# A change to a kernel

A Trainium2 kernel in raw Bass. Each change is traced through the code before it is run; then its result is given, and at the end why.

## The inputs

From the reference program:

~~~python
D_MODEL = 1024
BATCH = 1
SEQ = 512
DEPTH = 1
SSD_EXPAND = 2
D_SSD = SSD_EXPAND * D_MODEL
SSD_HEADDIM = 64
SSD_HEADS = D_SSD // SSD_HEADDIM
SSD_GROUPS = 8
SSD_STATE = 128
SSD_CONV = 4
SSD_CHUNK = 128
D_XBC = D_SSD + 2 * SSD_GROUPS * SSD_STATE
POOL_WINDOWS = (2, 4, 8, 16)
POOL_GROUPS = len(POOL_WINDOWS)
D_POOL = D_MODEL
POOL_GDIM = D_POOL // POOL_GROUPS
N_BRANCHES = 2
SPLIT_OFFSETS = (D_SSD, D_SSD + D_XBC, D_SSD + D_XBC + SSD_HEADS, D_SSD + D_XBC + SSD_HEADS + D_POOL)
D_IN_PROJ = D_SSD + D_XBC + SSD_HEADS + D_POOL + N_BRANCHES * D_MODEL
N_EXPERTS = 64
TOP_K = 8
N_EXPERT_GROUPS = 8
EXPERTS_PER_GROUP = N_EXPERTS // N_EXPERT_GROUPS
TOPK_GROUPS = 4
D_EXPERT = 256
D_SHARED = 256
ROUTED_SCALE = 2.5
MOE_BLOCK = 128
N_ADA = 6
EPS = 1e-6
DEPTH_2 = 2
N_A = DEPTH_2 // 2
N_B = DEPTH_2 - N_A
PLE_DIM = 256
RWKV_HEAD = 64
RWKV_HEADS = D_MODEL // RWKV_HEAD
DECAY_LORA = 64
ICLR_LORA = 64
GN_EPS = 64e-5
DIFF_HEAD = 64
ROPE_DIMS = DIFF_HEAD // 4
def setup_inputs(seed=0):
    out = dict(first_inputs(seed))
    for name, value in second_inputs(seed + 1).items():
        if name != "x":
            out[name + "_2"] = value
    return out
def setup_inputs(seed=0):
    import zlib
    import numpy as np
    out = dict(_drawn_inputs(seed))
    spreads = {}
    factors = {'D_skip': 3.647,
     'ssd_norm_g': 2.738,
     'pool_scale': 2.736,
     'norm_post_2': 3.162,
     'a_lnx_g_2': 3.975,
     'a_lnx_b_2': 2.958,
     'kv_norm_2': 3.965,
     'b_subln_2': 7.096,
     'ple_norm_2': 3.332}
    for name, (base, spread) in spreads.items():
        noise = np.random.default_rng([zlib.crc32(name.encode()), seed]).standard_normal(out[name].shape)
        drawn = base * np.exp(spread * noise) if base else spread * noise
        out[name] = jnp.asarray(drawn.astype(out[name].dtype))
    for name, factor in factors.items():
        out[name] = (out[name] * factor).astype(out[name].dtype)
    return out
~~~

## The kernel

This version passes the check below. Parts that the changes do not touch are left out, as marked.

~~~python
import numpy as np
import concourse.bass as bass
from concourse import mybir
F32 = mybir.dt.float32
I32 = mybir.dt.int32
ALU = mybir.AluOpType
ACT = mybir.ActivationFunctionType
AX = mybir.AxisListType
ds = bass.ds
P, T, D, KD, NT = 128, 512, 1024, 8, 4
HEAD = 64
E_ALL, F_E = 64, 256
# ... lines 13 to 17 left out
class Signal:
    def __init__(self, nc, book, name, by=1, first=0):
        self.sem, self.book, self.name, self.by, self.n = nc.alloc_semaphore(name), book, name, by, 0
        self.known = book.setdefault(name, {})
        self.named = {}
    def tick(self, *key):
        self.n += self.by
        if key:
            assert key not in self.named, (self.name, key)
            self.named[key] = self.n
        return self.sem, self.by
    def at(self, *key):
        if key not in self.named and key not in self.known:
            self.book.setdefault("unknown", set()).add((self.name, key))
        return self.sem, self.named.get(key, self.known.get(key, 1))
    def now(self):
        return self.sem, self.n
    def all(self):
        return self.sem, self.known.get("all", 1)
# ... lines 37 to 40 left out
class Steps:
    def __init__(self, K, name):
        make = lambda e: K.new_signal(f"{name}_{e}", 1)
        self.pe, self.act, self.dve, self.pool = make("products"), make("activations"), make("vectors"), make("pool")
FIRST = 4096
class Turns(Signal):
    first = FIRST
    def at(self, key, i):
        return self.sem, self.first + self.named.get((key,), self.known.get((key,), self.by)) + i * self.known.get("all", self.by)
    def now(self, i):
        return self.sem, self.first + self.n + i * self.known.get("all", self.by)
class TurnSteps:
    def __init__(self, K):
        self.pe, self.act, self.dve = K.new_turns("turn_products", 1), K.new_turns("turn_activations", 1), K.new_turns("turn_vectors", 1)
SPANS = ((0, 128), (0, 96), (96, 128), (0, 64), (64, 128), (0, 32), (32, 64))
def const_table():
    parts, cols = [], {}
    def put(name, a):
        a = np.asarray(a, np.float32)
        cols[name] = (sum(x.shape[1] for x in parts), a.shape[1])
# ... lines 61 to 63 left out
    wide = np.ones((P, 1))
    put("ident", r == c)
    put("ones", np.ones((P, P)))
    first = sum(x.shape[1] for x in parts)
# ... lines 68 to 108 left out
    return np.concatenate(parts, axis=1), cols, first, small
# ... lines 110 to 117 left out
class Weights:
    N = 6
    def __init__(self, K):
        self.K, self.next = K, 0
        self.slots = [K.sb(f"weights{n}", [P, 2048]) for n in range(self.N)]
        self.arrived = [K.new_signal(f"weights{n}_arrived") for n in range(self.N)]
        self.last = K.book.setdefault("weights_last", {})
    def take(self, n):
        self.next += n
        return self.next - n
    def tile(self, i, rows, cols):
        return self.slots[i % self.N][:, 0:rows * cols].rearrange("p (k n) -> p k n", n=cols)
    def tick(self, i):
# ... lines 131 to 139 stand in the diff
class Kernel:
    def __init__(self, nc, book):
        self.nc, self.book, self.signals = nc, book, []
        self.psum = nc.alloc_psum_tensor("psum_all", [P, 8, 512], F32)
        self.held = [None] * 8
        self.W = Weights(self)
        self.consts = self.sb("const_cols", [P, CONST_SMALL])
        self.vec = self.sb("vector_cols", [P, VEC_COLS])
        self.h = self.sb("h", [P, KD, T])
        self.u = self.sb("u", [P, KD, T])
        self.sq_both = self.sb("sq", [P, 2 * T])
        self.sq = [self.sq_both[:, n * T:n * T + T] for n in range(2)]
        self.rstd = self.sb("rstd", [P, T])
        self.mod = self.sb("mod", [P, 48])
        self.c_act = self.sb("c_act", [P, KD])
        self.ada = [self.sb(f"ada_sums{n}", [P, 256]) for n in range(2)]
        self.stat = self.sb("stat", [P, 64])
        self.eps, self.logs, self.log_at = self.stat[:, 24:28], self.stat[:, 40:60], 0
        self.join_w2, self.join_gain = self.stat[:, 8:16], self.stat[:, 28:36]
        self.BIG = 28000
        self.big = self.sb("big", [P, self.BIG])
        self.big_at = 0
    def sb(self, name, shape, dt=F32):
        return self.nc.alloc_sbuf_tensor(name, shape, dt)
    def new_signal(self, name, by=16):
# ... lines 165 to 167 left out
    def new_turns(self, name, by=16, first=FIRST):
        s = Turns(self.nc, self.book, name, by)
        s.first = first
        if first:
            self.nc.sync.sem_inc(s.sem, first)
        self.signals.append(s)
        return s
    def carve(self, *shape):
        n = int(np.prod(shape))
        a = self.big[:, self.big_at:self.big_at + n]
        self.big_at += n
        assert self.big_at <= self.BIG, self.big_at
        if len(shape) == 2:
            return a.rearrange("p (a b) -> p a b", b=shape[1])
        if len(shape) == 3:
            return a.rearrange("p (a b c) -> p a b c", b=shape[1], c=shape[2])
        return a
# ... lines 185 to 187 left out
    def col(self, name, k=0, n=1):
        a = VEC_AT[name] + k
        return self.vec[:, a:a + n]
    def bank(self, b, signal, *key):
        if self.held[b] is not None:
            s, k = self.held[b]
            self.nc.tensor.wait_ge(*s.at(*k))
        self.held[b] = signal, key
        return self.psum[:, b, :]
def load(K, i, view):
    if i >= K.W.N:
        K.nc.sync.wait_ge(*K.W.gone(i))
    K.nc.sync.dma_start(K.W.slots[i % K.W.N][:, 0:view.shape[-1]], view).then_inc(*K.W.tick(i))
def two_tiles(K, i, rows, n):
    return K.W.slots[i % K.W.N][:, 0:2 * rows * n].rearrange("p (a k n) -> p a k n", a=2, k=rows)
def products(pe, out, terms):
    for n, (lhsT, rhs) in enumerate(terms):
        last = pe.matmul(out, lhsT, rhs, start=n == 0, stop=n == len(terms) - 1)
    return last
def column_terms(w, j, src, rows=KD):
    return [(w[:, k, j * P:(j + 1) * P], src[:, k, :]) for k in range(rows)]
def transposes(K, pairs):
    for out, a in pairs:
        last = K.nc.tensor.transpose(out, a, K.c("ident")[0:a.shape[0], 0:a.shape[0]])
    return last
def tile(a, t):
    return a[:, t * P:(t + 1) * P]
# ... lines 215 to 221 left out
def pe_added_sum(K, q, name, last):
    pe = K.nc.tensor
    K.bank(7, q.act, name, "ln")
    pe.wait_ge(*q.dve.at(name, "added", last))
# ... lines 226 to 237 left out
def act_square_added(K, q, name, k, src):
# ... lines 239 to 241 left out
    act.activation(K.sq[k % 2][:, :], src, ACT.Square, scale=D ** -0.5).then_inc(*q.act.tick(name, "square", k))
def act_square(K, q, name, k, src):
# ... lines 244 to 246 left out
    act.activation(K.sq[k % 2][:, :], src, ACT.Square, scale=D ** -0.5).then_inc(*q.act.tick(name, "square", k))
def act_rstd(K, q, name):
# ... lines 249 to 253 left out
    act.activation(K.rstd[:, :], K.psum[:, 7, :], ACT.Ln, bias=K.eps[:, 0:1]).then_inc(*q.act.tick(name, "ln"))
    act.wait_ge(*q.act.now())
    act.activation(K.rstd[:, :], K.rstd[:, :], ACT.Exp, scale=-0.5).then_inc(*q.act.tick(name, "rstd"))
# ... lines 257 to 273 left out
    K.eps_here = q.dve.at("eps")
    act_rstd(K, q, "mix")
def dve_ada(K, q, s, i, after=None):
    dve, acc, w = K.nc.vector, K.ada[s % 2], K.W.tile(i, KD, 256)
    if after is not None:
        dve.wait_ge(*after)
    dve.wait_ge(*K.W.here(i))
    dve.tensor_scalar(acc[:, :], w[:, 0, :], K.c_act[:, 0:1], None, ALU.mult).then_inc(*q.dve.tick())
    for k in range(1, KD):
        dve.wait_ge(*q.dve.now())
        dve.scalar_tensor_tensor(acc[:, :], w[:, k, :], K.c_act[:, k:k + 1], acc[:, :], ALU.mult, ALU.add) \
            .then_inc(*(q.dve.tick() if k < KD - 1 else K.W.left(i, q.dve)))
def pe_ada(K, q, s, i, col):
    pe, acc = K.nc.tensor, K.ada[s % 2]
    pe.wait_ge(*q.dve.at("w", i))
    pe.matmul(K.psum[:, 6, col:col + 1], acc[:, 0:P], K.c("ones")[:, 0:1], start=True, stop=True)
    pe.matmul(K.psum[:, 6, col + 1:col + 2], acc[:, P:2 * P], K.c("ones")[:, 0:1], start=True, stop=True) \
        .then_inc(*q.pe.tick("ada", s))
# ... lines 292 to 296 left out
        at = 32 * (k % 4)
        ins = pe.matmul(K.psum[at:at + 32, b, 0:256], K.c_act[:, k:k + 1].to_broadcast([P, 32]), w[:, k, :],
                        start=k < 4, stop=k >= 4)
# ... lines 300 to 305 left out
    dve.tensor_scalar(K.ada[s % 2][:, :], K.psum[:, 4 + s % 2, 0:256], 1.0 / 32, None, ALU.mult).then_inc(*q.dve.tick("rows", s))
# ... lines 307 to 310 left out
        ins = pe.matmul(K.psum[:, 6, 2 * s + half:2 * s + half + 1], acc[:, half * P:half * P + P], K.c("ones")[:, 0:1],
                        start=True, stop=True)
# ... lines 313 to 338 left out
    dve.tensor_tensor(K.mod[:, 0:16], K.psum[:, 6, 0:16], K.col("b_ada", 0, 16), ALU.add) \
# ... lines 340 to 358 left out
class Ssd:
    def __init__(self, K):
        self.y = K.carve(16, T)
        self.headq, self.cdb = K.carve(4, NT, 32), K.carve(NT, 32)
        self.Dsk = K.carve(32)
        self.pre = [K.carve(T + 3) for _ in range(2)]
        self.post = [K.carve(4, T) for _ in range(2)]
        self.zs = [K.carve(NT, 256) for _ in range(2)]
        self.xs_tok, self.xdt, self.xdec = K.carve(NT, 256), K.carve(NT, 256), K.carve(NT, 256)
        self.B_tok, self.CB, self.prev = K.carve(NT, P), K.carve(NT, P), K.carve(NT, 256)
        self.ss, self.nss = K.carve(NT), K.carve(NT)
        at = K.big_at
        self.W, self.cs_all = K.carve(4, NT, P), K.carve(4, T)
        self.ytok, self.t1 = K.carve(NT, 256), K.carve(NT, 256)
        self.rows = K.big[0:32, at:at + 12 * T].rearrange("p (a b) -> p a b", b=T)
        self.scan = self.CB.rearrange("p a b -> p (a b)")
# ... lines 375 to 383 left out
        ins = pe.matmul(K.psum[0:32, 4, :], wt[:, k, :], K.u[:, k, :], start=k == 0, stop=k == KD - 1)
# ... lines 385 to 415 left out
    A = K.stat[0:32, 18:19]
# ... lines 417 to 577 left out
def ssd_act(K, X, q, qd, it, w0):
    act, b, f = K.nc.scalar, it, it + 1
    merge = lambda a: a.rearrange("p a b -> p (a b)")
    if b >= 0:
# ... lines 582 to 588 left out
        act.activation(merge(X.B_tok), K.psum[:, 6, :], ACT.Copy).then_inc(*q.act.tick("btok", b))
# ... lines 590 to 604 left out
    if b >= 0:
        act.wait_ge(*q.dve.at("ss", b))
        act.activation(X.nss, X.ss, ACT.Ln, scale=1.0 / 256, bias=K.eps[:, 0:1]).then_inc(*q.act.tick())
        act.wait_ge(*q.act.now())
        act.activation(X.nss, X.nss, ACT.Exp, scale=-0.5).then_inc(*q.act.tick("rstd", b))
    if f < 8:
        zs = X.zs[f % 2]
        act_silu(K, X, q, f, 3)
        for i in range(2):
            act.wait_ge(*(q.pe.at("Z", f, 0) if i == 0 else q.pe.at("w", w0 + 3 * f + 2)))
# ... lines 615 to 621 left out
def dve_conv(K, X, q, g, j):
# ... lines 623 to 626 left out
    dve.tensor_scalar(post, pre[:, 0:T], w(0), K.col("conv_b", c), ALU.mult, ALU.add).then_inc(*q.dve.tick())
# ... lines 628 to 631 left out
def ssd_dve(K, X, q, it):
# ... lines 633 to 672 left out
    if b >= 0:
        merge = lambda a: a.rearrange("p a b -> p (a b)")
        for i in range(2):
            two = slice(2 * i, 2 * i + 2)
            dve.wait_ge(*q.pe.at("Y", b, i))
# ... lines 678 to 688 left out
        dve.tensor_tensor(X.ytok, X.ytok, X.t1, ALU.add).then_inc(*q.dve.tick())
        dve.wait_ge(*q.dve.now())
        dve.wait_ge(*q.act.at("z", b, 1))
        dve.tensor_tensor(X.ytok, X.ytok, X.zs[b % 2], ALU.mult).then_inc(*q.dve.tick())
        dve.wait_ge(*q.dve.now())
        dve.tensor_tensor(X.t1, X.ytok, X.ytok, ALU.mult).then_inc(*q.dve.tick())
        dve.wait_ge(*q.dve.now())
        dve.tensor_reduce(X.ss, X.t1, AX.X, ALU.add).then_inc(*q.dve.tick("ss", b))
        dve.wait_ge(*q.act.at("rstd", b))
        dve.tensor_tensor(X.ytok, X.ytok, X.nss.unsqueeze(2).to_broadcast([P, NT, 256]), ALU.mult) \
# ... lines 699 to 713 stand in the diff
        load(K, w0 + 2 * gi + 1, A["t_pool"][gi])
PROJECT_BANK, MIX_BANK = (2, 0, 4, 2), (6, 0, 4, 6)
def pool_project_pe(K, q, gi, w0):
    pe, w = K.nc.tensor, K.W.tile(w0 + 2 * gi, KD, 256)
    pe.wait_ge(*K.W.here(w0 + 2 * gi))
    for j in range(2):
        b = PROJECT_BANK[gi] + j
        K.bank(b, q.act, "x", gi, j)
        products(pe, K.psum[:, b, :], column_terms(w, j, K.u)) \
            .then_inc(*(q.pe.tick("x", gi, 0) if j == 0 else K.W.left(w0 + 2 * gi, q.pe)))
def pool_pe(K, X, q, w0):
    pe = K.nc.tensor
    pool_project_pe(K, q, 2, w0)
    pool_project_pe(K, q, 3, w0)
    for gi in range(4):
        w = K.W.tile(w0 + 2 * gi + 1, 2, 256)
        pe.wait_ge(*K.W.here(w0 + 2 * gi + 1))
        for j in range(2):
# ... lines 732 to 738 stand in the diff
    for s in (before.pe, before.act, before.dve):
        act.wait_ge(*s.all())
    for n, win in enumerate(X.WINDOWS):
        at = CONST_COLS[f"inv{win}"][0]
        act.dma_start(X.inv[n], A["shape_consts"][:, at:at + T]).then_inc(*K.inv_in.tick(n))
    def copy_x(gi):
        for j in range(2):
            if gi >= 2:
                act.wait_ge(*q.dve.at("pooled", gi - 2, j))
            act.wait_ge(*(q.pe.at("x", gi, 0) if j == 0 else q.pe.at("w", w0 + 2 * gi)))
            act.activation(X.xp[gi % 2][j][:, X.PAD:], K.psum[:, PROJECT_BANK[gi] + j, :], ACT.Copy) \
                .then_inc(*q.act.tick("x", gi, j))
    def scale_mixed(gi):
        for j in range(2):
            act.wait_ge(*(q.pe.at("mixed", gi, 0) if j == 0 else q.pe.at("w", w0 + 2 * gi + 1)))
            act.activation(X.mixed[:, 2 * gi + j, :], K.psum[:, MIX_BANK[gi] + j, :], ACT.Copy,
                           scale=K.col("pool_scale", 2 * gi + j)).then_inc(*q.act.tick("mixed", gi, j))
    for gi in range(4):
        copy_x(gi)
    for gi in range(4):
        scale_mixed(gi)
def pool_dve(K, X, q, before, w0):
    dve, PAD = K.nc.vector, X.PAD
    for s in (before.pe, before.act, before.dve):
        dve.wait_ge(*s.all())
    for a in X.xp[0] + X.xp[1] + X.sums:
        dve.memset(a[:, 0:PAD], 0.0).then_inc(*q.dve.tick())
    for gi, win in enumerate(X.WINDOWS):
        for j in range(2):
            x = X.xp[gi % 2][j]
            cur, step, n = x, 1, 0
            dve.wait_ge(*q.act.at("x", gi, j))
            while step < win:
                nxt = X.sums[n % 2]
                dve.wait_ge(*q.dve.now())
                dve.tensor_tensor(nxt[:, PAD:], cur[:, PAD:], cur[:, PAD - step:PAD - step + T], ALU.add) \
                    .then_inc(*q.dve.tick())
                cur, step, n = nxt, 2 * step, n + 1
            other = X.sums[n % 2]
            dve.wait_ge(*q.dve.now())
            if j == 0:
# ... lines 780 to 840 stand in the diff
def residual_pe(K, X, q, before, w0):
    pe = K.nc.tensor
    pe.wait_ge(*before.dve.at("merged", KD - 1))
    for j in range(KD):
        w = w0 + j // 2
        if j % 2 == 0:
            pe.wait_ge(*K.W.here(w))
        K.bank(j % 4, q.dve, "h", j)
        products(pe, K.psum[:, j % 4, :], column_terms(K.W.tile(w, KD, 256), j % 2, X.merged)) \
            .then_inc(*(q.pe.tick("out", j) if j % 2 == 0 else K.W.left(w, q.pe)))
    pe_added_sum(K, q, "ffn", KD - 2)
    pe_last_sum(K, q, "ffn", KD - 1)
def residual_dve(K, q, before, w0):
    dve = K.nc.vector
    dve.wait_ge(*before.dve.at("mod"))
# ... lines 856 to 861 left out
    K.nc.vector.wait_ge(*q.act.at("ffn", "rstd"))
# ... lines 863 to 882 left out
BLOCKS = list(blocks())
# ... lines 884 to 895 left out
class Moe:
    TURN, AHEAD, RING, LEAD = 12, 8, 12, 6
    def __init__(self, K):
# ... lines 899 to 906 left out
        self.count, self.extra, self.upto, self.base, self.hot, self.hot2, self.one = (K.carve(E_ALL) for _ in range(7))
        self.minus, self.num, self.gx, self.wx = K.carve(1), K.carve(8), K.carve(NT), K.carve(NT)
        self.key, self.better, self.swap, self.order = K.carve(2), K.carve(E_ALL), K.carve(E_ALL), K.carve(E_ALL)
# ... lines 910 to 918 left out
        last = K.carve(D)
# ... lines 920 to 923 left out
    def part(self, r, n, rows, cols):
        return self.ring[LOAD_OF[r, n] % self.RING][:, 0:rows * cols].rearrange("p (k n) -> p k n", n=cols)
# ... lines 926 to 931 left out
def moe_sp(K, A, X, q, w0):
# ... lines 933 to 936 left out
    for t in range(NT):
        sp.wait_ge(*q.act.at("row", t, 1))
        sp.dma_start(K.u_rows[t * P:(t + 1) * P, :], X.x_rows[t]).then_inc(*K.u_stored.tick(t))
# ... lines 940 to 955 left out
def router_pe(K, X, q, qu, w):
    pe, wt = K.nc.tensor, K.W.tile(w, KD, E_ALL)
    pe.wait_ge(*K.W.here(w))
# ... lines 959 to 961 left out
        ins = pe.matmul(K.psum[half(k % 2), 5, :], wt[:, k, :], K.u[:, k, :], start=k < 2, stop=k >= KD - 2)
# ... lines 963 to 966 left out
        ins = pe.matmul(K.psum[:, 4, t * E_ALL:(t + 1) * E_ALL], tile(K.sq[0], t), K.c("eye64"), start=True, stop=True)
# ... lines 968 to 983 left out
def router_dve(K, X, q, before):
    dve, G = K.nc.vector, 8
    ts, tt = dve.tensor_scalar, dve.tensor_tensor
# ... lines 987 to 1003 left out
    other = X.gs.unsqueeze(2).to_broadcast([P, NT, G, G])
    this = X.gs.unsqueeze(3).to_broadcast([P, NT, G, G])
# ... lines 1006 to 1021 left out
    wide = lambda a: merge(a).unsqueeze(2).to_broadcast([P, NT * G, 8])
# ... lines 1023 to 1082 left out
        ins = pe.matmul(K.psum[:, 5, t * E_ALL:(t + 1) * E_ALL], tile(X.chosenT, t), X.swap[e], start=True, stop=True)
    ins.then_inc(*q.pe.tick("mine"))
    for t in range(NT):
        ins = pe.matmul(K.psum[:, 6, t * E_ALL:(t + 1) * E_ALL], tile(X.scoreT, t), X.swap[e], start=True, stop=True)
# ... lines 1087 to 1105 left out
def places_dve(K, X, q):
    dve = K.nc.vector
    ts, tt = dve.tensor_scalar, dve.tensor_tensor
# ... lines 1109 to 1115 left out
def extra_places_dve(K, X, q):
    dve = K.nc.vector
    ts, tt = dve.tensor_scalar, dve.tensor_tensor
# ... lines 1119 to 1141 left out
def select_dve(K, X, q, b):
    dve, n, parts = K.nc.vector, b % 2, BLOCKS[b]
# ... lines 1144 to 1146 left out
    for i, (r, first, start, end) in enumerate(parts):
# ... lines 1148 to 1157 left out
def list_dve(K, X, q, b):
    dve, info, rows, parts = K.nc.vector, X.info[b % X.TURN], K.rows[b % X.TURN], BLOCKS[b]
# ... lines 1160 to 1162 left out
    dve.tensor_copy(info[:, 0:2 + len(parts)], K.psum[:, 7, 0:2 + len(parts)]).then_inc(*q.dve.tick("rows", b))
    dve.wait_ge(*q.dve.now())
    dve.scalar_tensor_tensor(info[:, 6:7], info[:, 1:2], X.minus, info[:, 0:1], ALU.mult, ALU.add).then_inc(*q.dve.tick())
    for i, (_, _, start, end) in enumerate(parts[1:]):
# ... lines 1167 to 1170 left out
        for i, (_, _, start, end) in enumerate(parts):
# ... lines 1172 to 1204 left out
    for r, _, start, end in BLOCKS[b]:
# ... lines 1206 to 1208 left out
    pe, xT, bank = K.nc.tensor, X.xT[b % 2], b % 2
# ... lines 1210 to 1212 left out
        for r, _, _, _ in BLOCKS[b]:
# ... lines 1214 to 1247 left out
    for r, _, _, _ in BLOCKS[b]:
# ... lines 1249 to 1276 left out
def add_pool(K, X, q, e):
    pool, y, rows, parts = K.nc.gpsimd, X.y[e % len(X.y)], K.rows[e % X.TURN], BLOCKS[e]
# ... lines 1279 to 1288 left out
    pool.indirect_dma_start(K.total_rows, bass.IndirectOffsetOnAxis(ap=rows[:, n:n + 1], axis=0), y, None,
                            bounds_check=T - 1, oob_is_err=False, compute_op=ALU.add).then_inc(*K.added.tick(e))
    for i in range(1, len(parts)):
        pool.wait_ge(*(K.added_other.now() if K.added_other.n else K.cleared.at("all_in")))
        pool.indirect_dma_start(K.other_rows, bass.IndirectOffsetOnAxis(ap=rows[:, 2 + i:3 + i], axis=0), y, None,
                                bounds_check=T - 1, oob_is_err=False, compute_op=ALU.add) \
# ... lines 1295 to 1297 left out
def moe_pe(K, X, q, qu, w0):
    pe = K.nc.tensor
    wg, wu, wd = K.W.tile(w0 + 1, KD, F_E), K.W.tile(w0 + 2, KD, F_E), K.W.tile(w0 + 3, 2, D)
# ... lines 1301 to 1418 left out
def extra_dve_choose(K, X, q, i):
    dve = K.nc.vector
    ts, tt = dve.tensor_scalar, dve.tensor_tensor
# ... lines 1422 to 1445 left out
    dve, info, rows = K.nc.vector, X.info[0], K.rows[0]
# ... lines 1447 to 1464 left out
def extra_pe(K, X, q, i):
    pe, x, xT, s = K.nc.tensor, X.x_rows[0], X.xT[0], K.W.slots
    tiles = lambda n, rows, cols: s[n][:, 0:rows * cols].rearrange("p (k n) -> p k n", n=cols)
# ... lines 1468 to 1485 left out
        ins = products(pe, K.psum[:, 2 + half, :],
                       [(X.hidT[0][:, j, :], tiles(2, 2, D)[:, j, half * 512:half * 512 + 512]) for j in range(2)])
# ... lines 1488 to 1499 left out
    pool, rows = K.nc.gpsimd, K.rows[0]
    pool.wait_ge(*q.dve.at("rows", i))
    pool.sem_inc(K.waits_alone, 1)
    pool.indirect_dma_start(X.x_rows[0], None, K.u_rows, bass.IndirectOffsetOnAxis(ap=rows[:, 0:1], axis=0)) \
# ... lines 1504 to 1508 left out
    pool.indirect_dma_start(K.total_rows, bass.IndirectOffsetOnAxis(ap=rows[:, 1:2], axis=0), X.y[0], None,
                            compute_op=ALU.add).then_inc(*K.turn_added.tick("added"))
# ... lines 1511 to 1550 left out
    pe, rows = K.nc.tensor, slice(32 * (k % 4), 32 * (k % 4) + 32)
# ... lines 1552 to 1621 left out
class Inputs:
    def __init__(self, K):
        first = K.carve(KD, T)
        self.out = [K.carve(T) for _ in range(4)]
        self.dx = K.carve(KD, T)
        second, third = K.carve(KD, T), K.carve(KD, T)
        self.mix = {R_: second, K_: third, W_: first, A_: second, V_: third, G_: first}
        self.small = K.carve(T)
# ... lines 1630 to 1645 left out
        ins = pe.matmul(K.psum[:, j % 4, :], K.W.tile(w, KD, 256)[:, k, j % 2 * P:(j % 2 + 1) * P], X.mix[c][:, k, :],
                        start=k == 0, stop=k == KD - 1)
# ... lines 1648 to 1657 left out
    for first in (0, 4):
# ... lines 1659 to 1722 left out
    at = CONST_COLS["scan64"][0]
# ... lines 1724 to 1734 left out
def inputs_dve(K, X, q, before, w0):
# ... lines 1736 to 1743 left out
    def mixed(c, k):
# ... lines 1745 to 1772 left out
class Pairs:
    def __init__(self, K):
# ... lines 1775 to 1779 left out
        K.big_at = GATE_COLS + STORE_COLS
        self.ins, self.gate = [K.carve(5, T) for _ in range(2)], [K.carve(T) for _ in range(2)]
        self.scan, self.one_minus = K.carve(T), K.carve(KD)
        self.L, self.Em, self.Ep, self.En, self.kk, self.kk2, self.rl, self.k2 = (K.carve(T) for _ in range(8))
        self.be, self.ka, self.TaT = K.carve(T), K.carve(T), K.carve(T)
# ... lines 1785 to 1792 left out
        self.M, self.MT, self.N, self.NT, self.X, self.O16, self.O32, self.ak = spare[0:8]
# ... lines 1794 to 1845 left out
    K.nc.tensor.wait_ge(*q.dve.at("be", p))
# ... lines 1847 to 1983 left out
    pe, rows = K.nc.tensor, half(c % 2)
# ... lines 1985 to 1992 left out
        ins = pe.matmul(K.psum[rows, 4 + h, HEAD:P], al_rh(X, p, c)[half(h), 1, :], X.St[half(h), :], start=True, stop=True)
# ... lines 1994 to 1997 left out
    pe, n, rows, t = K.nc.tensor, p % 2, half(c % 2), c // 2
# ... lines 1999 to 2006 left out
        ins = pe.matmul(K.psum[half(h), 6, 0:HEAD], X.kat[n][rows, 2 * t + h, :], X.vt[n][rows, 2 * t + h, :], start=False, stop=True)
# ... lines 2008 to 2253 left out
    act.activation(X.Ep, X.L, ACT.Exp, scale=-SLOW).then_inc(*q.act.tick("Ep", p))
# ... lines 2255 to 2262 left out
    act.activation(X.En, X.L, ACT.Exp, scale=SLOW).then_inc(*q.act.tick("En", p))
# ... lines 2264 to 2268 left out
    act.activation(X.Em, X.Em, ACT.Exp, scale=-SLOW).then_inc(*q.act.tick("Em", p))
# ... lines 2270 to 2282 left out
    act.activation(X.rl, X.rl, ACT.Exp, scale=-0.5).then_inc(*q.act.tick("length", p))
# ... lines 2284 to 2348 left out
def mask_dve(K, X, q, p, name, key, dst, mask, part=None):
    dve, b = K.nc.vector, MIDDLE_BANK[name]
    dve.wait_ge(*q.pe.at(name, p))
    if part is None:
        src = K.psum[:, b:b + 2, 0:NT * HEAD].rearrange("p h (t n) -> p h t n", n=HEAD)
    else:
        src = K.psum[:, b:b + 2, :].rearrange("p h (t n) -> p h t n", n=P)[:, :, :, HEAD * part:HEAD * (part + 1)]
# ... lines 2356 to 2681 left out
class After:
    def __init__(self, K):
        self.out = K.carve(KD, T)
        self.pT = K.carve(2, T)
        self.sig = [K.carve(T) for _ in range(2)]
class EarlyOut:
    def __init__(self, K, q, w0, src, row_ready, banks):
        self.K, self.q, self.w0, self.src, self.row_ready, self.banks, self.made = K, q, w0, src, row_ready, banks, 0
    def pe(self, here, n):
        K, pe, cols = self.K, self.K.nc.tensor, len(self.banks)
# ... lines 2692 to 2706 left out
    def bank(self, j):
        return self.banks[j] if j < len(self.banks) else j % min(len(self.banks), 4)
# ... lines 2709 to 2716 left out
def after_pe(K, X, q, early, w0, more):
    pe = K.nc.tensor
    early.rest_pe()
    for j in range(len(early.banks), KD):
# ... lines 2721 to 2724 left out
        products(pe, K.psum[:, b, :], column_terms(K.W.tile(w, KD, 256), j % 2, early.src)) \
# ... lines 2726 to 2808 left out
class Attention:
    def __init__(self, K):
        self.o = K.carve(KD, T)
        self.hk = K.carve(KD, T)
        self.cos, self.sin = K.carve(T), K.carve(T)
        self.lq, self.lam = K.carve(4, HEAD), K.carve(8)
        self.q, self.k, self.v, self.gate = ([K.carve(T) for _ in range(2)] for _ in range(4))
        self.turned, self.of, self.sq = K.carve(T), K.carve(T), K.carve(T)
        self.probs = [K.carve(T) for _ in range(4)]
        self.pT = [K.carve(T) for _ in range(2)]
        self.st = K.carve(4, 2, 4)
# ... lines 2820 to 2970 left out
def attention_act(K, A, X, q, s, w0):
# ... lines 2972 to 2999 left out
    if front:
        act.wait_ge(*q.pe.at("w", w0 + 2 * f + 1))
        act.activation(X.v[f % 2], K.psum[:, 7, :], ACT.Copy).then_inc(*q.act.tick("v", f))
# ... lines 3003 to 3032 left out
def head_norm_dve(K, X, q, h):
    dve = K.nc.vector
    dve.wait_ge(*q.act.at("o rstd", h))
# ... lines 3036 to 3063 left out
def attention_start_act(K, A, X, q, before):
    act = K.nc.scalar
    for s in (before.pe, before.act, before.dve):
        act.wait_ge(*s.all())
# ... lines 3068 to 3074 left out
def attention_start_dve(K, X, q, before):
    dve = K.nc.vector
    for s in (before.pe, before.act, before.dve):
        dve.wait_ge(*s.all())
    for dst, name, at in ((K.u, "norm_pre_2", KD), (X.hk, "kv_norm_2", 0)):
        for k in range(KD):
            dve.scalar_tensor_tensor(dst[:, k, :], K.h[:, k, :], K.col(name, at + k), K.rstd[:, :], ALU.mult, ALU.mult) \
                .then_inc(*q.dve.tick("hk" if dst is X.hk else "u", k))
# ... lines 3083 to 3088 left out
    dve.tensor_tensor(lam[:, 2:3], lam[:, 1:2], lam[:, 0:1], ALU.subtract).then_inc(*q.dve.tick())
    dve.wait_ge(*q.dve.now())
    dve.tensor_scalar(lam[:, 2:3], lam[:, 2:3], LAM_INIT, None, ALU.subtract).then_inc(*q.dve.tick())
    dve.tensor_scalar(lam[:, 3:4], K.col("b_subln_2"), 1.0 - LAM_INIT, None, ALU.mult).then_inc(*q.dve.tick())
    dve.wait_ge(*q.dve.now())
    dve.wait_ge(*K.rope_in.at(1))
def first_mixer(K, A):
    q0, qd, q1, q2, q3, q4 = (Steps(K, n) for n in "start decay ssd pool comb mixed".split())
# ... lines 3097 to 3101 left out
    K.nc.scalar.wait_ge(*q0.dve.at("mod"))
# ... lines 3103 to 3111 left out
    for it in range(-1, 8):
        ssd_pe(K, X, q1, it, w, q2, w_pool)
        ssd_act(K, X, q1, qd, it, w)
        ssd_dve(K, X, q1, it)
        if it < 0:
            decay_pe_late(K, X, qd)
            decay_dve_late(K, X, qd)
            K.nc.vector.wait_ge(*qd.dve.now())
    K.big_at = 16 * T
    Y = X.y
    X = Pooling(K)
    pool_sp(K, A, w_pool)
# ... lines 3124 to 3137 stand in the diff
def experts(K, A, before):
    q, qx = Steps(K, "moe"), TurnSteps(K)
    K.big_at = 0
    X, w = Moe(K), K.W.take(4)
    moe_sp(K, A, X, q, w)
    moe_pe(K, X, q, before, w)
    moe_act(K, A, X, q, before, w)
    moe_dve(K, X, q, before, w)
# ... lines 3146 to 3148 left out
    w_inputs = K.W.take(INPUT_LOADS)
# ... lines 3150 to 3154 left out
def recurrence(K, A, before, w):
# ... lines 3156 to 3167 left out
    K.nc.vector.tensor_scalar(X.one_minus, K.col("a_k_a_2", 0, KD), -1.0, 1.0, ALU.mult, ALU.add).then_inc(*qp.dve.tick("one minus"))
# ... lines 3169 to 3176 left out
    for s in (qp.pe, qp.act, qp.dve):
        K.nc.sync.wait_ge(*s.all())
# ... lines 3179 to 3205 left out
def build_program(nc, A, out, book):
# ... lines 3207 to 3224 left out
    K.u_rows = nc.dram_tensor("u_rows", [T, D], F32, kind="Internal").ap()
# ... lines 3226 to 3245 left out
def kernel(**inputs):
    import concourse.bacc as bacc
    from concourse.bass_utils import run_bass_kernel_spmd
    a32 = {name: np.asarray(value, np.float32) for name, value in inputs.items()}
    def tiles(w, cols):
        k, n = w.shape
        return w.reshape(k // P, P, n // cols, cols).transpose(2, 1, 0, 3).reshape(n // cols, P, -1)
    def pairs(w1, w2):
        return np.concatenate([tiles(w1, P), tiles(w2, P)], axis=2)
    def experts(gate, up, down):
        one = lambda a, b, c: np.concatenate([tiles(a, F_E)[0], tiles(b, F_E)[0], tiles(c, D)[0]], axis=1)
        return np.concatenate([one(*e) for e in zip(gate, up, down)])
    w_in = a32["w_in"][0]
    columns = []
    for name, n in VECTORS:
        a = a32[name].reshape(-1)
        columns.append(np.pad(a, (0, n * P - a.size)).reshape(n, P).T)
    by_channel = lambda a: a.reshape(T, -1, P).transpose(2, 1, 0)
    arrays = {
        "vectors": np.concatenate(columns, axis=1), "shape_consts": CONSTS, "x_t": by_channel(a32["x"][0]),
        "p_t": np.stack([by_channel(a32["p_2"][n, 0]) for n in range(2)]),
        "t_ada": tiles(a32["w_ada"][0], 256), "t_z": tiles(w_in[:, 0:2048], 256), "t_x": tiles(w_in[:, 2048:4096], 256),
# ... lines 3268 to 3274 stand in the diff
        "t_rkvg": np.concatenate([tiles(w, 256) for w in a32["a_w_in_2"][0]]),
        "t_small": np.concatenate([tiles(a32[n][0], HEAD) for n in ("a_w1_2", "a_a1_2")]),
        "t_a_out": tiles(a32["a_w_out_2"][0], 256), "t_b_out": tiles(a32["b_w_out_2"][0], 256),
        "t_ple": np.concatenate([tiles(w, D) for w in a32["ple_w_2"]]),
        "t_ple_gate": np.concatenate([tiles(w, 256) for w in a32["ple_gate_2"]]),
        "t_qg": pairs(a32["b_w_in_2"][0][:, 0:D], a32["b_w_in_2"][0][:, D:2 * D]),
        "t_kv": pairs(a32["kv_w_2"][:, 0:D], a32["kv_w_2"][:, D:2 * D]),
    }
    for name in ("D_skip", "router_bias", "a_w2_2", "a_a2_2", "b_lambda_2"):
        arrays[f"in_{name}"] = a32[name]
# ... lines 3285 to 3294 left out
~~~

## The check

Each version is built for the chip and then run in the instruction-level simulator with its race detector on. The run must end, and the outputs must be finite and agree with the reference within bounds. A version can fail by a data race, a semaphore race, a deadlock, NaN or inf, wrong values, a read of memory that it has not written, or a refusal by the build. The simulator fills memory that was never written with NaN and refuses most reads of bytes that still belong to an earlier tile.

## Change 1, to the kernel above

~~~diff
--- before.py
+++ after.py
@@ -131,9 +131,12 @@
         return self.arrived[i % self.N].tick(i)
     def here(self, i):
         return self.arrived[i % self.N].at(i)
-    def left(self, i, signal):
+    def left(self, i, signal, also=None):
         self.last[i] = signal.name
-        return signal.tick("w", i)
+        inc = signal.tick("w", i)
+        if also is not None:
+            self.last[also], signal.named["w", also] = signal.name, signal.n
+        return inc
     def gone(self, i):
         signal = next((s for s in self.K.signals if s.name == self.last.get(i - self.N)), self.arrived[0])
         return signal.at("w", i - self.N)
@@ -699,15 +702,102 @@
             .then_inc(*q.dve.tick("y", b))
     if f < 8:
         dve_conv(K, X, q, f, 3)
+HALF = T // 2
+class Rows:
+    def __init__(self, src, extra):
+        n = src.shape[1] // 2
+        self.a11, self.a21, self.a12, self.a22 = src[:, 0:n, 0:HALF], src[:, 0:n, HALF:T], src[:, n:2 * n, 0:HALF], src[:, n:2 * n, HALF:T]
+        self.s1, self.s2, self.s4 = extra
+        self.s3 = self.a21
+class Columns:
+    def __init__(self, b1, b2, extra):
+        n = b1.shape[1] // 2
+        self.b11, self.b21, self.b12, self.b22 = b1[:, 0:n, :], b1[:, n:2 * n, :], b2[:, 0:n, :], b2[:, n:2 * n, :]
+        self.t1, self.t2, self.t4 = (e.rearrange("p (k m) -> p k m", m=P) for e in extra)
+        self.t3 = self.b12
+def in_three(a, cols=None):
+    n = a.shape[1] // 3
+    parts = [a[:, i * n:(i + 1) * n] for i in range(3)]
+    return parts if cols is None else [x.rearrange("p (k t) -> p k t", t=cols) for x in parts]
+class Seven:
+    def __init__(self, K, banks):
+        self.banks = a, b, c = banks
+        self.r1 = K.psum[:, a, 0:HALF]
+        self.r4, self.r6 = K.psum[:, b, 0:HALF], K.psum[:, b, HALF:T]
+        self.r7, self.r5 = K.psum[:, c, 0:HALF], K.psum[:, c, HALF:T]
+def rows_dve(K, q, key, R, src_read=None):
+    dve, tt = K.nc.vector, K.nc.vector.tensor_tensor
+    tt(R.s1, R.a21, R.a22, ALU.add).then_inc(*q.dve.tick())
+    dve.wait_ge(*q.dve.now())
+    tt(R.s2, R.s1, R.a11, ALU.subtract).then_inc(*q.dve.tick())
+    dve.wait_ge(*q.dve.now())
+    tt(R.s4, R.a12, R.s2, ALU.subtract).then_inc(*q.dve.tick())
+    if src_read is not None:
+        dve.wait_ge(*src_read)
+    tt(R.s3, R.a11, R.a21, ALU.subtract).then_inc(*q.dve.tick("rows", key))
+def columns_dve(K, q, n, B):
+    tt = K.nc.vector.tensor_tensor
+    tt(B.t1, B.b12, B.b11, ALU.subtract).then_inc(*q.dve.tick())
+    K.nc.vector.wait_ge(*q.dve.now())
+    tt(B.t2, B.b22, B.t1, ALU.subtract).then_inc(*q.dve.tick())
+    tt(B.t3, B.b22, B.b12, ALU.subtract).then_inc(*q.dve.tick())
+    K.nc.vector.wait_ge(*q.dve.now())
+    tt(B.t4, B.b21, B.t2, ALU.subtract).then_inc(*q.dve.tick("columns", n))
+def part(pe, out, w, x, first=True):
+    n = w.shape[1]
+    for k in range(n):
+        ins = pe.matmul(out, w[:, k, :], x[:, k, :], start=first and k == 0, stop=k == n - 1, skip_group_check=not first)
+    return ins
+def seven_pe(K, q, n, R, rows_event, B, Z, r1_read):
+    pe = K.nc.tensor
+    K.bank(Z.banks[0], *r1_read)
+    part(pe, Z.r1, B.b11, R.a11).then_inc(*q.pe.tick("P1", n))
+    pe.wait_ge(*q.dve.at("columns", n))
+    K.bank(Z.banks[1], q.dve, "c21", n)
+    part(pe, Z.r4, B.t4, R.a22).then_inc(*q.pe.tick("P4", n))
+    pe.wait_ge(*rows_event)
+    K.bank(Z.banks[2], q.dve, "c12", n)
+    part(pe, Z.r7, B.t3, R.s3)
+    part(pe, Z.r5, B.t1, R.s1).then_inc(*q.pe.tick("P5", n))
+    part(pe, Z.r6, B.t2, R.s2).then_inc(*q.pe.tick("P6", n))
+    pe.wait_ge(*q.act.at("p1", n))
+    part(pe, Z.r1, B.b21, R.a12, False).then_inc(*q.pe.tick("P2", n))
+    pe.wait_ge(*q.act.at("p5", n))
+    return part(pe, Z.r5, B.b22, R.s4, False)
+def seven_act(K, X, q, n, Z, p1_read, p5_read):
+    act = K.nc.scalar
+    act.wait_ge(*q.pe.at("P1", n))
+    if p1_read is not None:
+        act.wait_ge(*p1_read)
+    act.activation(X.p1, Z.r1, ACT.Copy).then_inc(*q.act.tick("p1", n))
+    act.wait_ge(*q.pe.at("P5", n))
+    if p5_read is not None:
+        act.wait_ge(*p5_read)
+    act.activation(X.p5, Z.r5, ACT.Copy).then_inc(*q.act.tick("p5", n))
+def seven_dve(K, X, q, n, Z, done, c21, c22, c12):
+    dve, tt = K.nc.vector, K.nc.vector.tensor_tensor
+    dve.wait_ge(*q.act.at("p1", n))
+    dve.wait_ge(*q.pe.at("P6", n))
+    tt(c12, Z.r6, X.p1, ALU.add).then_inc(*q.dve.tick("g", n))
+    dve.wait_ge(*q.dve.now())
+    dve.wait_ge(*done)
+    tt(c22, Z.r7, c12, ALU.add).then_inc(*q.dve.tick())
+    dve.wait_ge(*q.dve.now())
+    tt(c21, Z.r4, c22, ALU.add).then_inc(*q.dve.tick("c21", n))
+    dve.wait_ge(*q.act.at("p5", n))
+    dve.wait_ge(*q.dve.now())
+    tt(c22, c22, X.p5, ALU.add).then_inc(*q.dve.tick("c22", n))
+    tt(c12, Z.r5, c12, ALU.add).then_inc(*q.dve.tick("c12", n))
 class Pooling:
     WINDOWS, PAD = (2, 4, 8, 16), 16
     def __init__(self, K):
+        self.mixed, self.work = K.carve(KD, T), K.carve(12 * T)
+        at = self.spare_at = K.big_at
         self.inv = [K.carve(T) for _ in range(4)]
         self.xp = [[K.carve(self.PAD + T) for _ in range(2)] for _ in range(2)]
         self.sums = [K.carve(self.PAD + T) for _ in range(2)]
-        self.pooled = [K.carve(2, T) for _ in range(2)]
-        self.mixed, self.merged = K.carve(KD, T), K.carve(KD, T)
-        self.gate = [[K.carve(T) for _ in range(2)] for _ in range(2)]
+        self.pooled = [K.carve(2, T) for _ in range(4)]
+        K.big_at = at
 def pool_sp(K, A, w0):
     for gi in range(4):
         load(K, w0 + 2 * gi, A["t_xp"][gi])
@@ -732,7 +822,7 @@
             b = MIX_BANK[gi] + j
             K.bank(b, q.act, "mixed", gi, j)
             pe.wait_ge(*q.dve.at("pooled", gi, 1))
-            products(pe, K.psum[:, b, :], column_terms(w, j, X.pooled[gi % 2], 2)) \
+            products(pe, K.psum[:, b, :], column_terms(w, j, X.pooled[gi], 2)) \
                 .then_inc(*(q.pe.tick("mixed", gi, 0) if j == 0 else K.W.left(w0 + 2 * gi + 1, q.pe)))
 def pool_act(K, A, X, q, before, w0):
     act = K.nc.scalar
@@ -780,61 +870,174 @@
                 dve.wait_ge(*K.inv_in.at(3))
             dve.tensor_tensor(other[:, PAD:], cur[:, PAD:], X.inv[gi], ALU.mult).then_inc(*q.dve.tick())
             dve.wait_ge(*q.dve.now())
-            if gi >= 2 and j == 0:
-                dve.wait_ge(*q.pe.at("w", w0 + 2 * gi - 3))
-            dve.tensor_tensor(X.pooled[gi % 2][:, j, :], other[:, PAD:], x[:, PAD:], ALU.subtract) \
+            dve.tensor_tensor(X.pooled[gi][:, j, :], other[:, PAD:], x[:, PAD:], ALU.subtract) \
                 .then_inc(*q.dve.tick("pooled", gi, j))
-def combine_sp(K, A, w0):
-    for j in range(KD):
-        w = w0 + 5 * j
-        load(K, w, A["t_gates"][j])
-        load(K, w + 1, A["t_br_ssd"][j])
-        load(K, w + 2, A["t_br_pool"][j])
-        for n in range(2):
-            load(K, w + 3 + n, A["t_ada"][8 + 2 * j + n])
-def combine_pe(K, Y, X, q, before, w0):
+class Combine:
+    OUTER, LOADS = 4, 36
+    def __init__(self, K, Y, X, w0):
+        self.K, self.w0 = K, w0
+        K.big_at = X.spare_at
+        even, odd = K.carve(4 * T), K.carve(6 * T)
+        self.merged = K.carve(KD, T)
+        self.gate = [[X.work[:, (8 + 2 * j + i) * T:(9 + 2 * j + i) * T] for i in range(2)] for j in range(2)]
+        self.wide = [[even[:, 0:2 * T], even[:, 2 * T:4 * T], K.sq_both[:, :]], in_three(odd)]
+        self.narrow = [in_three(a[:, 0:3 * T]) for a in (even, odd)]
+        self.y_rows = Rows(Y, in_three(X.work, HALF))
+        self.u_rows = Rows(K.u, (Y[:, 0:4, 0:HALF], Y[:, 4:8, 0:HALF], Y[:, 8:12, HALF:T]))
+        self.mixed_rows = Rows(X.mixed, in_three(X.work[:, 0:6 * T], HALF))
+        self.p1, self.p5 = K.rstd[:, 0:HALF], K.rstd[:, HALF:T]
+        self.pool_c21, self.pool_c22, self.pool_c12 = (K.sq_both[:, i * HALF:(i + 1) * HALF] for i in range(3))
+        self.sets = [Seven(K, (0, 1, 2)), Seven(K, (3, 4, 5))]
+    def loads_of(self, n):
+        if n < self.OUTER:
+            return [self.w0 + 4 * n, self.w0 + 4 * n + 1]
+        m = n - self.OUTER
+        return [self.w0 + 16 + 5 * (m // 3) + (0, 1, 4)[m % 3]]
+    def ada_of(self, s):
+        return self.w0 + 4 * (s // 2) + 2 + s % 2 if s < 8 else self.w0 + 16 + 5 * ((s - 8) // 2) + 2 + s % 2
+    def unit(self, n):
+        K, loads = self.K, self.loads_of(n)
+        if n < self.OUTER:
+            return Columns(K.W.tile(loads[0], 16, P), K.W.tile(loads[1], 16, P), self.wide[n % 2])
+        if (n - self.OUTER) % 3 == 2:
+            w = K.W.tile(loads[0], KD, 256)
+            return Columns(w[:, :, 0:P], w[:, :, P:2 * P], self.narrow[n % 2])
+        w = two_tiles(K, loads[0], KD, P)
+        return Columns(w[:, 0], w[:, 1], self.narrow[n % 2])
+    def done(self, q, n):
+        return q.pe.at("w", self.loads_of(n)[-1])
+def combine_sp(K, A, C):
+    for a in range(C.OUTER):
+        for i in range(2):
+            load(K, C.loads_of(a)[i], A["t_br_ssd"][2 * a + i])
+        for s in (2 * a, 2 * a + 1):
+            load(K, C.ada_of(s), A["t_ada"][8 + s])
+    for jj in range(4):
+        n = C.OUTER + 3 * jj
+        for i in range(2):
+            load(K, C.loads_of(n + i)[0], A["t_gates"][2 * jj + i])
+        for s in (8 + 2 * jj, 9 + 2 * jj):
+            load(K, C.ada_of(s), A["t_ada"][8 + s])
+        load(K, C.loads_of(n + 2)[0], A["t_br_pool"][jj])
+def combine_ssd_pe(K, C, q, a):
+    pe, (first, second) = K.nc.tensor, C.loads_of(a)
+    pe.wait_ge(*K.W.here(first))
+    pe.wait_ge(*K.W.here(second))
+    seven_pe(K, q, a, C.y_rows, q.dve.at("rows", "y"), C.unit(a), C.sets[a % 2], (q.act, "c11", a)).then_inc(*K.W.left(second, q.pe, first))
+def combine_unit_pe(K, C, q, n):
+    pe, (i,) = K.nc.tensor, C.loads_of(n)
+    pe.wait_ge(*K.W.here(i))
+    if (n - C.OUTER) % 3 == 2:
+        rows, key, r1_read = C.mixed_rows, "mixed", (q.dve, "pool", n)
+    else:
+        rows, key, r1_read = C.u_rows, "u", (q.act, "c11", n)
+    seven_pe(K, q, n, rows, q.dve.at("rows", key), C.unit(n), C.sets[n % 2], r1_read).then_inc(*K.W.left(i, q.pe))
+def combine_pe(K, C, q, before):
     pe = K.nc.tensor
     K.bank(6, q.dve, "mod")
-    for j in range(KD):
-        w = w0 + 5 * j
-        wg = two_tiles(K, w, KD, P)
-        for i in range(2):
-            pe.wait_ge(*K.W.here(w))
-            K.bank(i, q.act, "gate", j, i)
-            products(pe, K.psum[:, i, :], column_terms(wg[:, i], 0, K.u)) \
-                .then_inc(*(q.pe.tick("gate", j) if i == 0 else K.W.left(w, q.pe)))
-        if j == 0:
-            pe.wait_ge(*before.act.all())
-        pe.wait_ge(*K.W.here(w + 1))
-        K.bank(2, q.dve, "ssd", j)
-        products(pe, K.psum[:, 2, :], column_terms(K.W.tile(w + 1, 16, P), 0, Y, 16)).then_inc(*K.W.left(w + 1, q.pe))
-        pe.wait_ge(*K.W.here(w + 2))
-        K.bank(3, q.dve, "pool", j)
-        products(pe, K.psum[:, 3, :], column_terms(K.W.tile(w + 2, KD, P), 0, X.mixed)).then_inc(*K.W.left(w + 2, q.pe))
-        for n in range(2):
-            pe_ada(K, q, 8 + 2 * j + n, w + 3 + n, 2 * (2 * j + n))
-def combine_act(K, X, q, w0):
-    act = K.nc.scalar
-    for j in range(KD):
-        for i in range(2):
-            if j >= 2 and i == 0:
-                act.wait_ge(*q.dve.at("merged", j - 2))
-            act.wait_ge(*(q.pe.at("gate", j) if i == 0 else q.pe.at("w", w0 + 5 * j)))
-            act.activation(X.gate[j % 2][i], K.psum[:, i, :], ACT.Sigmoid).then_inc(*q.act.tick("gate", j, i))
-def combine_dve(K, X, q, w0):
-    dve = K.nc.vector
-    for j in range(KD):
-        w, gate = w0 + 5 * j, X.gate[j % 2]
-        for n in range(2):
-            dve_ada(K, q, 8 + 2 * j + n, w + 3 + n, q.pe.at("ada", 6 + 2 * j + n) if j else None)
+    def ada(s):
+        pe_ada(K, q, 8 + s, C.ada_of(s), 2 * s)
+    pe.wait_ge(*before.act.all())
+    for a in range(C.OUTER):
+        combine_ssd_pe(K, C, q, a)
+        ada(2 * a)
+        ada(2 * a + 1)
+    for jj in range(4):
+        n = C.OUTER + 3 * jj
+        combine_unit_pe(K, C, q, n)
+        combine_unit_pe(K, C, q, n + 1)
+        ada(8 + 2 * jj)
+        ada(9 + 2 * jj)
+        combine_unit_pe(K, C, q, n + 2)
+def combine_act(K, C, q):
+    act = K.nc.scalar
+    def differences(n):
+        seven_act(K, C, q, n, C.sets[n % 2], q.dve.at("g", n - 1) if n else None, q.dve.at("c22", n - 1) if n else None)
+        act.wait_ge(*q.pe.at("P2", n))
+    for a in range(C.OUTER):
+        differences(a)
+        act.activation(C.merged[:, 2 * a, 0:HALF], C.sets[a % 2].r1, ACT.Copy).then_inc(*q.act.tick("c11", a))
+    for n in range(C.OUTER, C.OUTER + 12):
+        jj, m = (n - C.OUTER) // 3, (n - C.OUTER) % 3
+        if m == 2:
+            seven_act(K, C, q, n, C.sets[n % 2], q.dve.at("g", n - 1), q.dve.at("c22", n - 1))
+            continue
+        differences(n)
+        j = 2 * jj + m
+        gate = C.gate[j % 2]
+        if j >= 2:
+            act.wait_ge(*q.dve.at("merged", j - 2))
+        act.activation(gate[0][:, 0:HALF], C.sets[n % 2].r1, ACT.Sigmoid).then_inc(*q.act.tick("c11", n))
+        act.wait_ge(*q.dve.at("c21", n))
+        act.activation(gate[0][:, HALF:T], gate[0][:, HALF:T], ACT.Sigmoid).then_inc(*q.act.tick("gate", j, 0))
+        act.wait_ge(*q.dve.at("c22", n))
+        act.wait_ge(*q.dve.at("c12", n))
+        act.activation(gate[1], gate[1], ACT.Sigmoid).then_inc(*q.act.tick("gate", j, 1))
+def combine_columns_dve(K, C, q, n):
+    dve = K.nc.vector
+    for i in C.loads_of(n):
+        dve.wait_ge(*K.W.here(i))
+    if n >= 2:
+        dve.wait_ge(*C.done(q, n - 2))
+    columns_dve(K, q, n, C.unit(n))
+def combine_early_dve(K, C, q, before):
+    dve = K.nc.vector
+    combine_columns_dve(K, C, q, 0)
+    dve.wait_ge(*before.act.all())
+    rows_dve(K, q, "y", C.y_rows)
+def combine_ssd_dve(K, C, q, j):
+    dve, gate = K.nc.vector, C.gate[j % 2][0]
+    dve.wait_ge(*q.act.at("gate", j, 0))
+    dve.tensor_tensor(gate, gate, C.merged[:, j, :], ALU.mult).then_inc(*q.dve.tick("ssd", j))
+def combine_gate_dve(K, C, q, n):
+    j = 2 * ((n - C.OUTER) // 3) + (n - C.OUTER) % 3
+    gate = C.gate[j % 2]
+    seven_dve(K, C, q, n, C.sets[n % 2], C.done(q, n), gate[0][:, HALF:T], gate[1][:, HALF:T], gate[1][:, 0:HALF])
+def combine_pool_dve(K, C, q, n):
+    dve, Z, jj = K.nc.vector, C.sets[n % 2], (n - C.OUTER) // 3
+    seven_dve(K, C, q, n, Z, C.done(q, n), C.pool_c21, C.pool_c22, C.pool_c12)
+    for j, lo, hi in ((2 * jj, Z.r1, C.pool_c21), (2 * jj + 1, C.pool_c12, C.pool_c22)):
+        gate = C.gate[j % 2]
         dve.wait_ge(*q.act.at("gate", j, 1))
-        for i, name in enumerate(("ssd", "pool")):
-            dve.wait_ge(*q.pe.at("w", w + 1 + i))
-            dve.tensor_tensor(gate[i], gate[i], K.psum[:, 2 + i, :], ALU.mult).then_inc(*q.dve.tick(name, j))
         dve.wait_ge(*q.dve.now())
-        dve.tensor_tensor(X.merged[:, j, :], gate[0], gate[1], ALU.add).then_inc(*q.dve.tick("merged", j))
-    dve.wait_ge(*q.pe.at("ada", 23))
-    dve.tensor_tensor(K.mod[:, 16:48], K.psum[:, 6, 0:32], K.col("b_ada", 16, 32), ALU.add).then_inc(*q.dve.tick("mod"))
+        for part_of, src in ((slice(0, HALF), lo), (slice(HALF, T), hi)):
+            dve.tensor_tensor(gate[1][:, part_of], gate[1][:, part_of], src, ALU.mult) \
+                .then_inc(*(q.dve.tick("pool", n) if (j % 2, part_of.start) == (1, HALF) else q.dve.tick()))
+    for j in (2 * jj, 2 * jj + 1):
+        dve.wait_ge(*q.dve.now())
+        dve.tensor_tensor(C.merged[:, j, :], C.gate[j % 2][0], C.gate[j % 2][1], ALU.add).then_inc(*q.dve.tick("merged", j))
+def combine_dve(K, C, q, before):
+    dve = K.nc.vector
+    def ada(s):
+        dve_ada(K, q, 8 + s, C.ada_of(s), q.pe.at("ada", 6 + s) if s else None)
+    combine_early_dve(K, C, q, before)
+    for a in range(C.OUTER):
+        combine_columns_dve(K, C, q, a + 1)
+        ada(2 * a)
+        ada(2 * a + 1)
+        if a == C.OUTER - 1:
+            dve.wait_ge(*q.pe.at("P4", a))
+            rows_dve(K, q, "u", C.u_rows)
+        seven_dve(K, C, q, a, C.sets[a % 2], C.done(q, a), C.merged[:, 2 * a, HALF:T], C.merged[:, 2 * a + 1, HALF:T],
+                  C.merged[:, 2 * a + 1, 0:HALF])
+    for jj in range(4):
+        n = C.OUTER + 3 * jj
+        combine_columns_dve(K, C, q, n + 1)
+        if jj == 0:
+            rows_dve(K, q, "mixed", C.mixed_rows)
+        ada(8 + 2 * jj)
+        ada(9 + 2 * jj)
+        combine_gate_dve(K, C, q, n)
+        combine_ssd_dve(K, C, q, 2 * jj)
+        combine_columns_dve(K, C, q, n + 2)
+        combine_gate_dve(K, C, q, n + 1)
+        if jj < 3:
+            combine_columns_dve(K, C, q, n + 3)
+        combine_ssd_dve(K, C, q, 2 * jj + 1)
+        if jj == 3:
+            dve.wait_ge(*q.pe.at("ada", 23))
+            dve.tensor_tensor(K.mod[:, 16:48], K.psum[:, 6, 0:32], K.col("b_ada", 16, 32), ALU.add).then_inc(*q.dve.tick("mod"))
+        combine_pool_dve(K, C, q, n + 2)
 def residual_sp(K, A, w0):
     for i in range(4):
         load(K, w0 + i, A["t_out"][i])
@@ -3124,14 +3327,14 @@
     pool_pe(K, X, q2, w_pool)
     pool_act(K, A, X, q2, q1, w_pool)
     pool_dve(K, X, q2, q1, w_pool)
-    w = K.W.take(40)
-    combine_sp(K, A, w)
-    combine_pe(K, Y, X, q3, q2, w)
-    combine_act(K, X, q3, w)
-    combine_dve(K, X, q3, w)
+    C = Combine(K, Y, X, K.W.take(Combine.LOADS))
+    combine_sp(K, A, C)
+    combine_pe(K, C, q3, q2)
+    combine_act(K, C, q3)
+    combine_dve(K, C, q3, q2)
     w = K.W.take(4)
     residual_sp(K, A, w)
-    residual_pe(K, X, q4, q3, w)
+    residual_pe(K, C, q4, q3, w)
     residual_dve(K, q4, q3, w)
     residual_act(K, q4)
     return q4
@@ -3268,7 +3471,7 @@
         "t_BC": pairs(w_in[:, 4096:5120], w_in[:, 5120:6144]), "t_dt": tiles(w_in[:, 6144:6176], 32),
         "t_xp": tiles(w_in[:, 6176:7200], 256), "t_gates": pairs(w_in[:, 7200:8224], w_in[:, 8224:9248]),
         "t_pool": np.concatenate([tiles(w, 256) for w in a32["pool_w"][0]]), "t_br_ssd": tiles(a32["w_br_ssd"][0], P),
-        "t_br_pool": tiles(a32["w_br_pool"][0], P), "t_out": tiles(a32["w_out"][0], 256),
+        "t_br_pool": tiles(a32["w_br_pool"][0], 256), "t_out": tiles(a32["w_out"][0], 256),
         "t_router": tiles(a32["w_router"][0], E_ALL),
         "t_shared": experts(a32["ws_gate"], a32["ws_up"], a32["ws_down"]),
         "t_experts": experts(a32["we_gate"][0], a32["we_up"][0], a32["we_down"][0]),
~~~

### Trace

1. The hunks, in order.
- `left` gains `also`, so one tick can free two weight slots.
- New `Rows`, `Columns`, `Seven`, `rows_dve`, `columns_dve`, `part`, `seven_pe`, `seven_act` and `seven_dve`: a seven-product block multiply on three PSUM banks, with halves of 256 tokens.
- `Pooling` carves `mixed`, `work` (12T), then scratch, with `pooled` now four buffers. The matching PE index and the DVE wait on reuse change.
- `combine_*` is rewritten: units 0..3 for SSD, then 12 units for gates and pool, 36 loads, bank sets (0,1,2) and (3,4,5), bank 6 for ada.
- `first_mixer` uses `C`. `t_br_pool` is tiled by 256.

2. Algebra. s1=a21+a22, s2=s1-a11, s4=a12-s2, s3=a11-a21; t1=b12-b11, t2=b22-t1, t3=b22-b12, t4=b21-t2. With g=P1+P6: c22 is g+P7+P5, c21 is g+P7+r4 where r4 is a22·(b21-t2), c12 is g+P5+P3, and c11 is P1+P2. These are Winograd's forms, and the sign of t4 matches the addition. Gate tiles put c11/c21 in gate[0] and c12/c22 in gate[1]. Pool pairs (r1, c21) with 2jj and (c12, c22) with 2jj+1. The values are right.

3. In-place writes. s3 overwrites a21 after s1 has read it, behind `dve.wait_ge(*q.dve.now())`. No product reads a21 itself. t3 overwrites b12 in the weight slot after t1 has read it, and the products use b11, b21, b22 and t1..t4. This closes.

4. Space. Pooling starts at 16T=8192: mixed to 12288, work to 18432, inv to 20480, xp (4·528) to 22592, sums to 23648, pooled (4·1024) to 27744, under 28000. Combine from 18432: even to 20480, odd to 23552, merged to 27648. Both fit.

5. Is pool scratch overwritten too early? `combine_columns_dve(K, C, q, 0)` runs before the wait on `before.act.all()` and writes even (exactly `inv`) and `sq_both`. The last `inv` read is a DVE op followed by a wait on `now()`. odd and merged overlap xp, sums and pooled, and are first written after `before.act.all()`, whose "mixed" ticks need the PE reads of pooled. Closed.

6. Bits in PSUM. Bank a holds only r1. P2 uses start False, so it adds onto P1, whose columns are set. In bank c, r7 ends, then r5 starts. The Trainium skill's PSUM page says `first_mm` clears bits and not data, so r7 stays, and P3 adds to r5, whose bits are the last set. In bank b, r4 is complete before r6 starts. Closed.

7. Bank collisions. ACT reads r1 after P1 while PE works in banks b and c; P2 waits on p1. ACT reads r5 after P5 while PE writes b and then a; P3 waits on p5. DVE reads r6 after P6 and r7 only after `done`, which follows p5. Reuse at n+2 waits on c11 (or "pool"), c21 and c12. Each of these follows the earlier reads of its bank. DVE's r4 read and ACT's r1 read are in different banks. Clean.

8. y rows live in work: s1 [0,4T), s2 [4T,8T), s4 [8T,12T). Gates occupy [8T,12T). Their first writer is unit 4: ACT after P2(4), DVE after P6(4). Matmuls finish in order, so P3(3) has read s4. mixed rows use [0,6T) after `seven_dve(3)` waited on done(3). Closed.

9. u rows use Y[0:8, low] and Y[8:12, high], which are parts of a11 and a22 of Y. `dve.wait_ge(*q.pe.at("P4", a))` for a=3 covers the last P1 and P4 of the SSD units. P2 reads Y[8:16, low], and s3 is Y[0:8, high]; neither is touched. P4(3) needs columns(3), issued at a=2, and c21(1), so there is no cycle.

10. p1/p5 in rstd: ACT waits on g(n-1) and c22(n-1), the DVE ops that read them. DVE's columns(n) waits on done(n-2), which frees the half of even/odd being written. wide[0] puts t4 in sq_both for units 0 and 2; pool results use it from unit 6.

11. Load order, N=6. a=0: +0,+1 Y, +2,+3 ada. columns(2) at a=1 needs +8,+9, freed by ada 0 and 1, while +6,+7 need `also` and the tick of unit 0. columns(3) needs +12,+13, so also +10,+11, which wait on unit 1, finished before `seven_dve(1)` ended. columns(4) needs +16 after ada 4. jj=0: ada(8) needs +18, freed by unit 3. columns(7) needs +21, freed by ada 7. jj=1: columns(10) needs +26, freed by unit 6, finished. The last load is 16+15+4=35, matching LOADS=36. Each view has 2048 columns. No cycle.

12. Gates. ACT's c11 for unit 7 waits on merged 0, which DVE gives after pool unit 6. ACT has already served unit 6 and issued p1/p5 of unit 7. DVE's pool(6) needs only done(6), gate ticks 0 and 1 and earlier values. It moves. Ticks of merged on DVE are followed by a `now()` wait in the next columns before g rewrites gate[1].

13. ada. The old code passed None for both sums of j=0. The new one has `q.pe.at("ada", 6 + s) if s else None`. For s=1 the key is ("ada", 7), but `pe_ada(K, q, 8 + s, ...)` names only 8..23 on this Steps. So `at` adds the key to `book["unknown"]` and returns value 1. At run time this is a wait for the first tick, P1(0), which needs nothing from the DVE sums. It is satisfied by one engine's ordered increments. ada buffer 1 was last read in the start phase, long finished. For s=2 the key is 8, correct. Whether the build rejects a leftover unknown key stands in omitted lines (3285 to 3294 or the builder), so it is undecided by the text.

14. Operands. Each `tensor_tensor` has at most one PSUM input, outputs are fp32, and matmul outputs are 256 columns. residual's banks 0..3 wait on c11(14), c21(14), c12(14) and "pool"(15). merged moved to 23552..27648. The MoE's early writes against it are in omitted lines.

15. Weighing. The riskiest new access is the reuse of Y for u's rows, closed by the P4 wait. No race, deadlock or wrong value follows from the printed lines. The real doubt is the key ("ada", 7): harmless as a wait, fatal only if an unseen check refuses unknown names. The forecast is a narrow pass, with a build refusal as the alternative.

Verdict before the run: it passes the check (chance of passing: 54 in 100).

### Result

The version passed the check. It also gave the right result on a Trainium2 chip.

## Why change 1 passed

A near version failed with a semaphore race:

~~~text
SemaphoreRace: PE (I-3003) increments semaphore 187:comb_products from 6 to 7 and is not ordered after DVE (I-3904)'s wait for it >= 4, which can be met by PE (I-2984) (incremented it to 4) and also by this update: on hardware the wait may pass after either.
~~~

From that version to this one:

~~~diff
--- before.py
+++ after.py
@@ -132,7 +132,10 @@
     def here(self, i):
         return self.arrived[i % self.N].at(i)
-    def left(self, i, signal):
+    def left(self, i, signal, also=None):
         self.last[i] = signal.name
-        return signal.tick("w", i)
+        inc = signal.tick("w", i)
+        if also is not None:
+            self.last[also], signal.named["w", also] = signal.name, signal.n
+        return inc
     def gone(self, i):
         signal = next((s for s in self.K.signals if s.name == self.last.get(i - self.N)), self.arrived[0])
@@ -921,6 +924,5 @@
     pe.wait_ge(*K.W.here(first))
     pe.wait_ge(*K.W.here(second))
-    seven_pe(K, q, a, C.y_rows, q.dve.at("rows", "y"), C.unit(a), C.sets[a % 2], (q.act, "c11", a)).then_inc(*K.W.left(first, q.pe))
-    pe.sem_inc(*K.W.left(second, q.pe))
+    seven_pe(K, q, a, C.y_rows, q.dve.at("rows", "y"), C.unit(a), C.sets[a % 2], (q.act, "c11", a)).then_inc(*K.W.left(second, q.pe, first))
 def combine_unit_pe(K, C, q, n):
     pe, (i,) = K.nc.tensor, C.loads_of(n)
~~~

The easiest place to break was the end of each SSD unit, where one product chain frees two weight slots. The near version put `K.W.left(first, q.pe)` on the last matmul and then issued `pe.sem_inc(*K.W.left(second, q.pe))`. In unit 0 the ticks of `comb_products` are P1=1, P4=2, P5=3, P6=4, P2=5, last matmul=6, so the separate increment is 7. The message reports exactly 6 to 7, unordered after a DVE wait for at least 4. That wait is likely `dve.wait_ge(*q.pe.at("P6", n))` in `seven_dve`, and I-2984 is likely the P6 matmul.

The rule comes from the Trainium skill's PSUM page. A sequencer instruction waits only for earlier instructions to be dispatched, while an increment attached to an engine instruction fires on completion. The stray increment could therefore stand in for an earlier tick, and DVE could read `Z.r6` before P6 had finished.

Now `.then_inc(*K.W.left(second, q.pe, first))` gives the last matmul one tick. `self.last[also], signal.named["w", also] = signal.name, signal.n` records value 6 for the other slot as well. Every `comb_products` tick in the printed combine code rides on a matmul, and matmuls complete in program order, so a count names one product. `gone` for either slot waits for the matmul after which neither tile is read.

The trace in hindsight. The forecast was right. Step 15 decided it, at low confidence. The trace missed the main point, though. Step 1 notes that "one tick can free two weight slots" and step 11 relies on "the tick of unit 0", but neither asks whether the increment sits on a matmul or on the sequencer. Step 15 instead names the reuse of Y as the riskiest access. Step 13's doubt is settled: key ("ada", 7) is indeed unnamed on this signal and `at` falls back to 1, and the pass shows that no check refused it. Steps 13 and 14 left points to omitted lines (the unknown-key check and the MoE's early writes against `merged`); the passing run reports no fault at either.

To carry over. When one chain of matmuls must release two resources on a counting semaphore that other waits also use, check that the release is a single increment attached to the last matmul with both names recorded at its value, not an extra `pe.sem_inc` from the sequencer that is ordered neither after those waits nor after the increments they count.
